# A change to a kernel

A Trainium2 kernel in raw Bass. Each change is traced through the code before it is run; then its result is given, and at the end why.

## The inputs

From the reference program:

~~~python
D_MODEL = 1024
BATCH = 1
SEQ = 512
DEPTH = 1
SB_HEADS = 8
SB_HEAD_DIM = 64
SB_WIDTH = SB_HEADS * SB_HEAD_DIM
SB_BLOCK = 128
GDN_HEADS = 4
GDN_HEAD_DIM = 128
GDN_WIDTH = GDN_HEADS * GDN_HEAD_DIM
GDN_CONV = 4
GDN_CHUNK = 64
D_MIX = SB_WIDTH + GDN_WIDTH
D_IN = 3 * SB_WIDTH + 4 * GDN_WIDTH + 2 * GDN_HEADS
PEER_HEADS = 8
PEER_NKEYS = 128
PEER_EXPERTS = PEER_NKEYS * PEER_NKEYS
PEER_DKEY = 256
PEER_HALF = PEER_DKEY // 2
PEER_TOPK = 16
PEER_TOKEN_BLOCK = 128
EPS = 1e-6
kernel_name = 'hybrid_stickbreak_gdn_peer'
_drawn_inputs = setup_inputs
def setup_inputs(seed: int = 0) -> dict:
    key = jax.random.key(seed)
    ks = jax.random.split(key, 17)
    f32 = jnp.float32
    L = DEPTH
    def nrm(k, shape, scale):
        return jax.random.normal(k, shape, f32) * scale
    def gain(k, shape):
        return 1.0 + 0.02 * jax.random.normal(k, shape, f32)
    dt = jnp.exp(jax.random.uniform(ks[8], (L, GDN_HEADS), f32, math.log(1e-3), math.log(1e-1)))
    return {
        'x': jax.random.normal(ks[0], (BATCH, SEQ, D_MODEL), f32),
        'norm1_g': gain(ks[1], (L, D_MODEL)),
        'w_in': nrm(ks[2], (L, D_MODEL, D_IN), D_MODEL ** -0.5),
        'sb_q_norm_g': gain(ks[3], (L, SB_HEAD_DIM)),
        'sb_k_norm_g': gain(ks[4], (L, SB_HEAD_DIM)),
        'sb_out_norm_g': gain(ks[5], (L, SB_HEAD_DIM)),
        'gdn_conv_w': nrm(ks[6], (L, GDN_CONV, 3 * GDN_WIDTH), GDN_CONV ** -0.5),
        'gdn_a_log': jnp.log(jax.random.uniform(ks[7], (L, GDN_HEADS), f32, 1.0, 16.0)),
        'gdn_dt_bias': dt + jnp.log(-jnp.expm1(-dt)),
        'gdn_out_norm_g': gain(ks[9], (L, GDN_HEAD_DIM)),
        'w_out': nrm(ks[10], (L, D_MIX, D_MODEL), D_MIX ** -0.5),
        'norm2_g': gain(ks[11], (L, D_MODEL)),
        'peer_w_q': nrm(ks[12], (L, D_MODEL, PEER_HEADS * PEER_DKEY), D_MODEL ** -0.5),
        'peer_keys1': nrm(ks[13], (L, PEER_HEADS, PEER_NKEYS, PEER_HALF), PEER_HALF ** -0.5),
        'peer_keys2': nrm(ks[14], (L, PEER_HEADS, PEER_NKEYS, PEER_HALF), PEER_HALF ** -0.5),
        'peer_u': nrm(ks[15], (L, PEER_EXPERTS, D_MODEL), D_MODEL ** -0.5),
        'peer_v': nrm(ks[16], (L, PEER_EXPERTS, D_MODEL), PEER_TOPK ** -0.5),
    }
def setup_inputs(seed=0):
    import zlib
    import numpy as np
    out = dict(_drawn_inputs(seed))
    spreads = {}
    factors = {'sb_q_norm_g': 5.552,
     'sb_k_norm_g': 6.448,
     'sb_out_norm_g': 3.399,
     'gdn_out_norm_g': 15.256,
     'norm2_g': 13.034}
    for name, (base, spread) in spreads.items():
        noise = np.random.default_rng([zlib.crc32(name.encode()), seed]).standard_normal(out[name].shape)
        drawn = base * np.exp(spread * noise) if base else spread * noise
        out[name] = __import__('jax').numpy.asarray(drawn.astype(out[name].dtype))
    for name, factor in factors.items():
        out[name] = (out[name] * factor).astype(out[name].dtype)
    return out
~~~

## The kernel

This version passes the check below. Parts that the changes do not touch are left out, as marked.

~~~python
import math
from contextlib import ExitStack
import concourse.bass as bass
from concourse import mybir
ALU = mybir.AluOpType
ACT = mybir.ActivationFunctionType
AX = mybir.AxisListType
F32 = mybir.dt.float32
I32 = mybir.dt.int32
U32 = mybir.dt.uint32
P = 128
D = 1024
T = 512
NT = T // P
DC = D // P
SBH, SBD = 8, 64
SBW = SBH * SBD
GH, GD = 4, 128
GW = GH * GD
CONV = 4
EPS = 1e-6
COL_GQ, COL_Z = 3 * SBW, 3 * SBW + 3 * GW
COL_AB = COL_Z + GW
PH, NKEYS, HALF, TOPK = 8, 128, 128, 16
NS = 2 * PH
SEL = PH * TOPK
# ... lines 27 to 30 left out
GT = 2
NG = NT // GT
TG = GT * P
BLOCK_COL = {"gq": COL_GQ, "gk": COL_GQ + GW, "gv": COL_GQ + 2 * GW, "z": COL_Z,
             "sq": 0, "sk": SBW, "sv": 2 * SBW}
CHANNELS = ("gq", "gk", "gv")
BLOCKS = [["gk", "gq", "gv", "z", "sk", "sq", "sv"], ["sk", "sq", "sv", "gk", "gq", "gv", "z"]]
WCOLS = 256
NBLK = 2 * len(BLOCKS[0])
NUNIT = 2 * NBLK
WRING = [3, 2]
AT_ONCE = [4, 2, 1, 1]
# ... lines 43 to 45 left out
UH = 2
UK = UH * TOPK
NQ = P // UK
UNITS = NT * PH // UH
# ... lines 50 to 56 stand in the diff
        out.append(m)
        want = len(extra) * (i + 1) // len(main)
        out += extra[j:want]
        j = want
    return out
# ... lines 62 to 68 left out
def recur(t):
    return [("nw", t, 0), ("vn", t, 0), ("os", t, 0), ("on", t, 0)]
def stick(tiles):
    steps = [(t, i) for t in tiles for i in range(SBH // AT_ONCE[t])]
    out = []
    for k in range(len(steps) + 2):
        if k < len(steps):
            out.append(("z",) + steps[k])
        if 1 <= k <= len(steps):
            out.append(("r",) + steps[k - 1])
        if k >= 2:
            out.append(("o",) + steps[k - 2])
    return out
def route(t):
    return [("h2T", t, 0), ("h2T", t, 1), ("q", t, 0), ("q", t, 1), ("s", t, 0), ("q", t, 2), ("s", t, 1),
            ("q", t, 3), ("s", t, 2), ("s", t, 3)]
def first_group():
    after = {0: [("ga", 0, 0)], 1: [("silu", 0, 0), ("ga", 0, 1)], 4: [("silu", 0, 3), ("ss", 0, 0)],
             5: [("silu", 0, 4), ("ga", 0, 2)], 8: [("silu", 0, 7), ("ss", 0, 1)],
             10: [("silu", 0, 9), ("qk", 0, 0), ("qk", 1, 0)], 13: [("mv", 0, 0)], 14: [("mv", 1, 0), ("mk", 0, 0)],
             15: [("mk", 1, 0)], 18: [("sn", 0, 1)], 19: [("sn", 1, 1)], 20: [("sback", 0, 1)],
             21: [("sback", 1, 1)], 22: [("sn", 0, 0)], 23: [("sn", 1, 0)], 24: [("sback", 0, 0)], 25: [("sback", 1, 0)]}
    head, late = [], []
    for u in range(NUNIT):
        at = head if u <= 5 else late
        at.append(("proj", 0, u))
        at += after[u] if u in after else [("silu", 0, u - 1)] if 1 <= u <= 12 else []
    chains = []
# ... lines 97 to 106 stand in the diff
             6: ("sn", 2, 0), 7: ("sn", 3, 0), 8: ("sback", 2, 0), 9: ("sback", 3, 0)}
    for u in range(12):
        out.append(("proj", 1, u))
        if u in norms:
            out.append(norms[u])
    out += stick([2, 3]) + [("osn", 2, 0), ("osn", 3, 0), ("ga", 1, 0)]
    for u in range(12, NUNIT):
        out.append(("proj", 1, u))
# ... lines 115 to 141 stand in the diff
    return at
def banks_of(step, turn):
    kind, t, i = step
    a, b = [(4, 5), (6, 7), (0, 1), (0, 1)][t]
    if kind in ("bc", "os") or kind == "y" and 1 <= i < NL - 1:
        return [a, b]
    if kind in ("kk", "x", "mk", "nw"):
        return [a]
    if kind in ("qk", "y", "mv", "vn"):
        return [b]
    if kind == "z":
# ... lines 153 to 170 stand in the diff
    BEFORE, AT = first_group(), places()
    ORDER = BEFORE + [step for n in sorted(AT) for step in AT[n]]
    USE, filled_so_far, turn = {}, [0] * 8, 0
    for step in ORDER:
        got = banks_of(step, turn)
        for slot, b in enumerate(got):
# ... lines 177 to 183 left out
    with ExitStack() as ctx:
# ... lines 185 to 188 left out
        arena = sb("arena", [P, 203 * KB])
        def at(kb, *shape):
            n = math.prod(shape)
            o = int(kb * KB)
            v = arena[:, o:o + n]
            if len(shape) == 2:
                v = v.rearrange("p (a b) -> p a b", a=shape[0])
            elif len(shape) == 3:
                v = v.rearrange("p (a b c) -> p a b c", a=shape[0], b=shape[1])
            return v
        xs = at(0, NT, D)
        S = at(189, GH, P)
# ... lines 201 to 205 left out
        wab = at(187.5, DC, 2 * GH)
# ... lines 207 to 211 left out
        wbuf = [[at(24 + 8 * i, DC, WCOLS) for i in range(3)], [at(146 + 8 * i, DC, WCOLS) for i in range(2)]]
# ... lines 213 to 218 left out
        ztok = [at(170, GT, GW), at(174, GT, GW)]
        stage = {"sk": [at(142.25, GT, SBW), at(174, GT, SBW)], "sq": [at(146.25, GT, SBW), at(178, GT, SBW)]}
# ... lines 221 to 229 stand in the diff
            return [at(k, GH, P) for k in (i0, i1, i2, i2)]
        decT, kbT, AT_, TI, XW = (of_tiles(48 + 2 * i, 58 + 2 * i, 138 + 2 * i) for i in range(5))
        TT, qdT, attnT, kd, kbe, vb, nwT = (of_tiles(96 + 2 * i, 80 + 2 * i, 148 + 2 * i) for i in range(7))
        nv = of_tiles(110, 94, 182)
        og_sq = [at(k, GW) for k in (8, 12, 184, 184)]
# ... lines 235 to 241 stand in the diff
        UB, VB = 8, 8
        v_row = [at(16 + 4 * i, D) for i in range(VB)]
        u_row = [at(48 + 4 * i, D) for i in range(UB)]
        zrows = [at(80, UK * ZG), at(84.5, UK * ZG)]
        eid = [at(89 + 0.5 * i, SEL).bitcast(U32) for i in range(2)]
        gates = [at(90 + 0.5 * i, SEL) for i in range(2)]
# ... lines 248 to 257 left out
        g2b = at(106, D)
        qs = [at(110, NS, P), at(122, NS, P)]
        h2T = at(118, DC, P)
        iota = sb("iota", [P, TOPK])
        ident = sb("ident", [P, P])
# ... lines 263 to 272 left out
        st = sb("st", [P, 4, 32])
# ... lines 274 to 277 left out
        psum = ctx.enter_context(nc.psum_tensor("psum", [P, 8, 512], F32))
        bank = [psum[:, i] for i in range(8)]
# ... lines 280 to 282 left out
        w_block_in = [[sem(f"w{g}{i}_in") for i in range(WRING[g])] for g in range(NG)]
        x_in = [sem(f"x{t}_in") for t in range(NT)]
        res_in = [sem(f"res{t}_in") for t in range(NT)]
        bank_full = [sem(f"bank{b}_full") for b in range(8)]
        bank_read = [sem(f"bank{b}_read") for b in range(8)]
# ... lines 288 to 294 left out
        def filled(kind, t, i=0, slot=0):
            b, n = USE[kind, t, i, slot]
            return bank_full[b], n
        def read(kind, t, i=0, slot=0):
            b, n = USE[kind, t, i, slot]
            return bank_read[b], n
        def bank_for(kind, t, i=0, slot=0):
# ... lines 302 to 309 left out
        block = ctx.enter_context(nc.Block())
# ... lines 311 to 321 stand in the diff
                w_block(0, b)
            for b in range(WRING[0], NBLK):
                w_block(0, b)
                if b == WRING[0]:
                    sp.wait_ge(*filled("ht", 0, DC - 1))
# ... lines 327 to 350 stand in the diff
            for b in range(NBLK):
                w_block(1, b)
# ... lines 353 to 369 stand in the diff
                for q in range(NQ):
                    sp.dma_start(out_d[q * UK:(q + 1) * UK, i], xs[q::NQ, i]).then_inc(s["stored"], 16)
            sp.wait_ge(s["stored"], 16 * NQ * NT)
        @block.gpsimd
        def _(pool):
# ... lines 375 to 379 left out
            tri(ident[:], ones[:], ALU.is_equal, 0, 1, -1, 0.0).then_inc(s["ident_rdy"], 1)
# ... lines 381 to 411 left out
            def gather_u(i, c):
                n = i * SEL + c
                if c % TOPK == 0:
                    pool.wait_ge(s["eid_rdy"], i * PH + c // TOPK + 1)
# ... lines 416 to 429 left out
            pool.wait_ge(*filled("wo", 1, 1))
            for n in range(NT * SEL + UK):
                k, j = divmod(n, UK)
                if n < NT * SEL:
                    gather_u(*divmod(n, SEL))
                if n == UK // 2:
                    pool.wait_ge(s["h2p_rdy"], 1)
                    pool.wait_ge(*filled("h2T", 0, 1))
                    pool.memset(zrows[0], 0.0)
                    pool.memset(zrows[1], 0.0).then_inc(s["z_clear"], 1)
                if k == 1 and j == 0:
                    pool.wait_ge(*filled("q", 1, 3))
# ... lines 442 to 444 left out
        def _(pe):
# ... lines 446 to 450 left out
            def project(g, u):
                name, part, k = unit(g, u)
                slot, b = u // 2 % WRING[g], u // 2
                ps = claim("proj", g, u)
                if k == 0:
                    pe.wait_ge(w_block_in[g][slot], 16 * (b // WRING[g] + 1))
# ... lines 457 to 464 left out
                mm.then_inc(filled("proj", g, u)[0], 1)
            def gate_steps(g, i):
                if i == 0:
                    ps = claim("ga", g, 0)
                    pe.wait_ge(s["wab_in"], 16)
# ... lines 470 to 608 left out
            def step_(kind, t, i):
# ... lines 610 to 619 left out
                elif kind == "ss":
# ... lines 621 to 626 left out
                    mm.then_inc(filled("ss", t, i)[0], 1)
                elif kind == "sback":
# ... lines 629 to 633 left out
                    mm.then_inc(filled("sback", t, i)[0], 1)
                elif kind in ("z", "r", "o"):
                    attention(kind, t, i)
                elif kind == "mix":
# ... lines 638 to 640 left out
                    else:
                        pe.wait_ge(s["on_rdy"], t + 1)
# ... lines 643 to 645 left out
                    mm.then_inc(filled("mix", t, i)[0], 1)
                elif kind == "wo":
                    ps = claim("wo", t, i)
                    for a in range(2):
                        pe.wait_ge(*read("mix", t, a))
                    if i == 0:
                        pe.wait_ge(s["wout_in"], 16 * DC * (t // GT + 1))
                    for c in range(DC):
                        mm = pe.matmul(ps, mixT[t][:, c], w_out_s[t // GT][c][:, i * 512:(i + 1) * 512], start=c == 0, stop=c == DC - 1)
                    mm.then_inc(filled("wo", t, i)[0], 1)
                elif kind == "h2T":
                    ps = claim("h2T", t, i)
                    pe.wait_ge(s["h2_rdy"], t + 1)
                    for c in range(4):
                        mm = pe.transpose(ps[:, c * P:(c + 1) * P], h2[t][:, (4 * i + c) * P:(4 * i + c + 1) * P], ident[:])
                    mm.then_inc(filled("h2T", t, i)[0], 1)
                elif kind == "q":
                    ps = claim("q", t, i)
                    if i == 0:
                        pe.wait_ge(s["wq_in"], 16 * DC * (t // GT + 1))
                        for a in range(2):
                            pe.wait_ge(*read("h2T", t, a))
# ... lines 668 to 672 left out
                elif kind == "s":
                    ps = claim("s", t, i)
                    pe.wait_ge(*read("q", t, i))
                    pe.wait_ge(s["keys_in"], 16 * (t // GT + 1))
# ... lines 677 to 683 stand in the diff
                if j == 0:
                    if k % (SEL // UK) == 0:
# ... lines 686 to 690 left out
                        for half in range(2):
                            pe.wait_ge(*read("wo", i, half))
# ... lines 693 to 711 left out
            for n in range(NT * SEL + UK):
                for step in AT.get(n, []):
                    step_(*step)
                k, j = divmod(n, UK)
                if k >= 1 and j % NQ == NQ - 1:
                    rows(k - 1, j - NQ + 1)
# ... lines 718 to 724 stand in the diff
                    (ggc[:], gdn_out_norm_g[0].rearrange("(p o) -> p o", o=1))]
            for i, g in enumerate((sb_q_norm_g, sb_k_norm_g, sb_out_norm_g)):
                for half in range(2):
                    pars.append((sgc[half * SBD:(half + 1) * SBD, i:i + 1], g[0].rearrange("(p o) -> p o", o=1)))
            for dst, src in pars:
                act.dma_start(dst, src).then_inc(s["par_in"], 16)
            act.wait_ge(s["g1_in"], 16)
            def gate_steps(g, i):
# ... lines 733 to 738 stand in the diff
                    act.activation(gt2[:, tiles], gt2[:, tiles], ACT.Exp)
                    act.activation(gt3[:, tiles], ab[:, tiles, GH:], ACT.Exp, scale=-1.0)
                    act.drain()
# ... lines 742 to 747 stand in the diff
                    act.activation(ekd[:, tiles], sums[:, 1], ACT.Exp)
# ... lines 749 to 751 left out
            def projected(g, u):
                name, part, k = unit(g, u)
                ps = bank_for("proj", g, u)[:, 0:TG]
                act.wait_ge(*filled("proj", g, u))
                if name in CHANNELS:
# ... lines 757 to 759 left out
                    ins = act.copy(raw[g][n % 2][:, CONV - 1:], ps)
                elif name == "z":
                    ins = act.activation(ztok[g][:, k, part * WCOLS:(part + 1) * WCOLS], ps, ACT.Silu)
                else:
                    dst = sv[g] if name == "sv" else stage[name][g]
                    ins = act.copy(dst[:, k, part * WCOLS:(part + 1) * WCOLS], ps)
                ins.then_inc(read("proj", g, u)[0], 1)
            def silu(g, u):
                name, part, k = unit(g, u)
                n = UNITS_DONE.index(("proj", g, u))
                act.wait_ge(s["conv_done"], n + 1)
                dst = {"gk": gkT, "gq": gqT, "gv": gvT}[name][g][:, 2 * part + k]
                act.activation(dst, conv[g][n % 2], ACT.Silu).then_inc(s["silu_done"], 1)
            def attention(kind, t, i):
                n, g = STICKS.index((t, i)), t // GT
# ... lines 775 to 780 stand in the diff
                    act.activation(e, bank_for("z", t, i)[:, 0:width], ACT.Abs)
# ... lines 782 to 785 left out
                elif kind == "r":
# ... lines 787 to 789 left out
                    act.activation(wts[g][n % 2][:, 0:width], bank_for("z", t, i)[:, 0:width], ACT.Exp).then_inc(read("z", t, i)[0], 1)
# ... lines 791 to 795 left out
            def step_(kind, t, i):
# ... lines 797 to 809 left out
                elif kind == "ss":
                    act.drain()
                    if i:
                        act.wait_ge(*filled("ss", t, 0))
# ... lines 814 to 820 left out
                elif kind == "sback":
                    act.wait_ge(*filled("sback", t, i))
                    act.activation((skT if i else sqT)[g][:, :, t % GT * P:(t % GT + 1) * P], heads(bank_for("sback", t, i)), ACT.Copy,
                                   scale=sgc[:, i:i + 1]).then_inc(read("sback", t, i)[0], 1)
                elif kind in ("z", "r", "o"):
                    attention(kind, t, i)
                elif kind == "bc":
# ... lines 828 to 832 left out
                    for h in range(GH):
                        ins = act.activation(decT[t][:, h], decT[t][:, h], ACT.Exp, bias=ngc[:, t, h:h + 1])
                    ins.then_inc(s["dec_rdy"], 1)
                elif kind == "mk":
# ... lines 837 to 839 left out
                    for h in range(GH):
                        act.activation(kd[t][:, h], ps[:, h], ACT.Copy, scale=ekd[:, t, h:h + 1])
                        ins = act.activation(kbe[t][:, h], ps[:, h], ACT.Copy, scale=nbe[:, t, h:h + 1])
                    ins.then_inc(read("mk", t)[0], 1)
                elif kind == "mv":
                    act.wait_ge(s["gate_dve"], 3 * g + 2)
                    act.wait_ge(*filled("mv", t))
                    for h in range(GH):
                        ins = act.activation(vb[t][:, h], heads(bank_for("mv", t))[:, h], ACT.Copy, scale=beta[:, t, h:h + 1])
# ... lines 849 to 852 left out
                elif kind == "os":
# ... lines 854 to 857 left out
                    act.copy(og[g][:, t % GT], bank_for("os", t)).then_inc(read("os", t)[0], 1)
                elif kind == "osn":
# ... lines 860 to 862 left out
                    act.activation(osb_sq[t], osb[g][:, t % GT], ACT.Square).then_inc(s["osq_rdy"], 1)
                elif kind == "mix":
                    act.wait_ge(*filled("mix", t, i))
                    if t == 3 and i == 0:
                        act.wait_ge(*filled("wo", 2, 1))
                    gain = ggc[:] if i else sgc[:, 2:3]
                    act.activation(mixT[t][:, 4 * i:4 * i + 4], heads(bank_for("mix", t, i)), ACT.Copy, scale=gain
                                   ).then_inc(read("mix", t, i)[0], 1)
                elif kind == "h2T":
                    act.wait_ge(*filled("h2T", t, i))
                    if t and i == 0:
                        act.wait_ge(*filled("q", t - 1, 3))
                    act.copy(h2T[:, 4 * i:4 * i + 4], heads(bank_for("h2T", t, i))).then_inc(read("h2T", t, i)[0], 1)
                elif kind == "q":
                    act.wait_ge(*filled("q", t, i))
                    if t >= 2:
                        act.wait_ge(s["picked"], (t - 1) * PH)
                    act.copy(qs[t % 2][:, 4 * i:4 * i + 4], heads(bank_for("q", t, i))).then_inc(read("q", t, i)[0], 1)
                elif kind == "s":
                    act.wait_ge(*filled("s", t, i))
                    act.copy(qs[t % 2][:, 4 * i:4 * i + 4], heads(bank_for("s", t, i))).then_inc(read("s", t, i)[0], 1)
# ... lines 884 to 889 left out
            def finish(i):
                act.wait_ge(s["v_free"], SEL * (i + 1))
                for half in range(2):
                    ins = act.copy(xs[:, i, half * 512:(half + 1) * 512], bank[6 + half])
                ins.then_inc(s["y_out"], 1)
            def load_h2(i):
                act.wait_ge(s["h2_rdy"], i + 1)
                if i:
                    act.wait_ge(s["u_free"], i * SEL)
                else:
                    for b in (4, 5):
                        act.wait_ge(bank_read[b], BEFORE_USES[b])
                for half in range(2):
                    ins = act.copy(bank[4 + half], h2[i][:, half * 512:(half + 1) * 512])
                ins.then_inc(s["h2p_rdy"], 1)
            def gelu(k):
                c = slice(k % (SEL // UK) * UK, (k % (SEL // UK) + 1) * UK)
                act.wait_ge(s["dots_rdy"], k + 1)
                act.activation(gel[:, c], dots[:, c], ACT.Gelu).then_inc(s["gel_rdy"], 1)
            for step in BEFORE:
                step_(*step)
            for n in range(NT * SEL + 1):
                i, c = divmod(n, SEL)
                if i and c == 0 and i < NT:
# ... lines 914 to 919 stand in the diff
                    soft(SOFT[n])
                for step in AT.get(n, []):
                    step_(*step)
            finish(NT - 1)
        @block.vector
        def _(dve):
# ... lines 926 to 941 left out
            def scale_x(g):
# ... lines 943 to 950 left out
                dve.tensor_scalar(xn[g][:, 1], xn[g][:, 1], sc[:, 1:2], None, ALU.mult).then_inc(s["xn_rdy"], 1)
            def conv_unit(g, u):
                name, part, k = unit(g, u)
# ... lines 954 to 959 left out
                dve.wait_ge(*read("proj", g, u))
# ... lines 961 to 967 left out
                for j in range(1, CONV):
                    dve.drain()
                    ins = dve.scalar_tensor_tensor(c, r[:, j:j + TG], w[:, j:j + 1], c, ALU.mult, ALU.add)
# ... lines 971 to 1008 left out
                dve.tensor_copy(st[:, 3, 0:n], bank_for("ss", g, i)[:, 0:n]).then_inc(read("ss", g, i)[0], 1)
# ... lines 1010 to 1018 left out
            def norm_heads(v, sq, extra):
                ss, rs = st[:, 3, 0:SBH], st[:, 0, 0:SBH]
# ... lines 1021 to 1037 left out
            def delta(kind, t, i):
# ... lines 1039 to 1046 left out
                    dve.tensor_tensor(decT[t], heads(bank_for("bc", t)), causal_add[:].unsqueeze(1).to_broadcast([P, GH, P]), ALU.add
                                      ).then_inc(read("bc", t)[0], 1)
                    dve.wait_ge(s["silu_done"], 12 * g + 4)
                    dve.wait_ge(*filled("bc", t, 0, 1))
                    dve.tensor_tensor(kbT[t], gkT[g][:, :, tile_], heads(bank_for("bc", t, 0, 1)), ALU.mult
                                      ).then_inc(read("bc", t, 0, 1)[0], 1)
# ... lines 1053 to 1055 left out
                    dve.tensor_tensor(AT_[t], heads(bank_for("kk", t)), decT[t], ALU.mult).then_inc(read("kk", t)[0], 1)
                elif kind == "qk":
# ... lines 1058 to 1060 left out
                    dve.tensor_tensor(attnT[t], heads(bank_for("qk", t)), decT[t], ALU.mult).then_inc(read("qk", t)[0], 1)
# ... lines 1062 to 1077 left out
                elif kind == "os":
                    dve.wait_ge(*filled("os", t, 0, 1))
# ... lines 1080 to 1082 left out
                    dve.tensor_tensor(S, S, heads(bank_for("os", t, 0, 1)), ALU.add).then_inc(read("os", t, 0, 1)[0], 1)
                    dve.drain()
                    dve.engine_nop().then_inc(s["s_rdy"], 1)
                elif kind == "on":
                    ss, rs = st[:, 3, 0:GH], st[:, 0, 0:GH]
                    dve.wait_ge(*read("os", t))
                    dve.wait_ge(s["rs_rdy"], 2 * g + 2)
                    for u in range(unit_of(g, "z", 0, 0), unit_of(g, "z", 1, 1) + 1):
                        dve.wait_ge(*read("proj", g, u))
# ... lines 1092 to 1099 left out
                    for h in range(GH):
                        c = slice(h * GD, (h + 1) * GD)
                        ins = dve.scalar_tensor_tensor(og[g][:, t % GT, c], og[g][:, t % GT, c], rs[:, h:h + 1], ztok[g][:, t % GT, c],
                                                       ALU.mult, ALU.mult)
                    ins.then_inc(s["on_rdy"], 1)
            def norm2(t):
                xt = xs[:, t]
                if t >= 2:
                    dve.wait_ge(s["h2p_rdy"], t)
                    dve.wait_ge(*filled("h2T", t - 1, 1))
                if t == 0:
                    dve.wait_ge(s["g2_in"], 16)
                dve.drain()
                dve.tensor_tensor_reduce(h2[t], xt, xt, 1.0, 0.0, ALU.mult, ALU.add, st[:, 3, 0:1])
                dve.drain()
                rsqrt(st[:, 0, 0:1], st[:, 3, 0:1], 1.0 / D, EPS)
                dve.scalar_tensor_tensor(h2[t], xt, st[:, 0, 0:1], g2b, ALU.mult, ALU.mult).then_inc(s["h2_rdy"], 1)
            def step_(kind, t, i):
                g = t // GT
                if kind == "ht" and i == 0:
                    scale_x(t)
                elif kind == "proj" and unit(t, i)[0] in CHANNELS:
# ... lines 1122 to 1131 left out
                elif kind == "osn":
                    dve.wait_ge(s["osq_rdy"], t + 1)
                    norm_heads(osb[g][:, t % GT], osb_sq[t], 1.0).then_inc(s["osn_rdy"], 1)
                elif kind == "wo":
                    dve.wait_ge(*filled("wo", t, i))
                    dve.wait_ge(res_in[t], 16)
                    xv = xs[:, t, i * 512:(i + 1) * 512]
# ... lines 1139 to 1144 stand in the diff
            def top16(out, idx, vals, left):
                for o, i_, v, l_ in zip(out, idx, vals, left):
# ... lines 1147 to 1153 left out
                    dve.max(o[:, 8:16], l_)
                dve.drain()
# ... lines 1156 to 1170 stand in the diff
                top16([best], [pos], [cand], [crest])
                dve.drain()
# ... lines 1173 to 1178 stand in the diff
                for e, q in ((eq1, pos1), (eq2, pos2)):
                    dve.tensor_tensor(e, q.unsqueeze(2).to_broadcast([P, TOPK, TOPK]), idb16, ALU.is_equal)
                dve.drain()
                for e, a in ((eq1, 0), (eq2, 1)):
                    dve.tensor_tensor(e, e, topi[:, a].unsqueeze(1).to_broadcast([P, TOPK, TOPK]), ALU.mult)
                dve.drain()
                dve.tensor_reduce(id1, eq1, AX.X, ALU.add)
                dve.tensor_reduce(id2, eq2, AX.X, ALU.add)
                dve.drain()
                dve.scalar_tensor_tensor(into_id[:, c], id1, float(NKEYS), id2, ALU.mult, ALU.add).then_inc(s["eid_rdy"], 1)
                if h % UH == UH - 1:
                    k = (t * PH + h) // UH
                    if k >= 2 * PH // UH:
# ... lines 1192 to 1197 stand in the diff
                dve.wait_ge(s["e_out"], k + 1)
                dve.tensor_reduce(esum[:, 0:UH], v, AX.X, ALU.add)
                dve.drain()
                dve.reciprocal(erec[:, 0:UH], esum[:, 0:UH])
# ... lines 1202 to 1213 left out
                dve.tensor_tensor(zrows[k % 2].rearrange("p (g x) -> p g x", x=ZG)[:, :, 0:NQ].rearrange("p (a b) x -> p a b x", a=NQ),
                                  wT.rearrange("p (a b) -> p a b", a=NQ).unsqueeze(3).to_broadcast([P, NQ, UK // NQ, NQ]),
                                  quarter.unsqueeze(1).unsqueeze(1).to_broadcast([P, NQ, UK // NQ, NQ]),
                                  ALU.mult).then_inc(s["z_rdy"], 1)
# ... lines 1218 to 1224 stand in the diff
                if i and c == 0:
                    dve.wait_ge(s["h2p_rdy"], i + 1)
                dve.wait_ge(u_in[n % UB], 16 * (n // UB + 1))
                dve.tensor_tensor_reduce(u_row[n % UB], u_row[n % UB], h2p, 1.0, 0.0, ALU.mult, ALU.add,
                                         dots[:, c:c + 1]).then_inc(s["u_free"], 1)
                if c % UK == UK - 1:
                    dve.drain()
# ... lines 1232 to 1239 stand in the diff
_OUTS = ((1, T, D), "float32")
def kernel(**inputs):
    import numpy as _np
    import concourse.bacc as _bacc
# ... lines 1244 to 1256 stand in the diff
        args.append(nc.dram_tensor(f"in_{name}", v.shape, _mybir.dt.from_np(v.dtype), kind="ExternalInput").ap())
    out = nc.dram_tensor("out_0", _OUTS[0], _mybir.dt.from_np(_np.dtype(_OUTS[1])), kind="ExternalOutput").ap()
    layer_kernel(nc, *args, out)
    r = _run(nc, [arrays], core_ids=[0])
    return r.results[0]["out_0"]
~~~

## The check

Each version is built for the chip and then run in the instruction-level simulator with its race detector on. The run must end, and the outputs must be finite and agree with the reference within bounds. A version can fail by a data race, a semaphore race, a deadlock, NaN or inf, wrong values, a read of memory that it has not written, or a refusal by the build. The simulator fills memory that was never written with NaN and refuses most reads of bytes that still belong to an earlier tile. The race detector takes semaphore waits and drains, with what follows from them, as order. Queue order serves between TensorE's matmuls and transposes, except in the row-tile case below; on another engine it does not order a compute instruction's write after an earlier compute instruction's read, whatever the distance. It also counts as data races, when nothing orders them, two engines on one PSUM bank and 32-partition quadrant, reads included; two matmuls from different row tiles of one tiling mode into one bank and quadrant; and two Pool instructions in which different Q7 cores both read or both write the same 16 partitions, the cores being counted from each operand's start partition. A wait on an engine's compute instruction covers its earlier compute instructions. Most reads of SBUF or PSUM bytes last written under another tensor's name are refused, padding included.

## Change 1, to the kernel above

~~~diff
--- before.py
+++ after.py
@@ -50,7 +50,9 @@
 ZG, ZW = 36, 32
 CHOOSE_AT, CHOOSE_EVERY = SEL - 15, 14
 CHOSEN = {max((i - 1) * SEL + CHOOSE_AT + CHOOSE_EVERY * h, h): (i, h) for i in range(NT) for h in range(PH)}
-SOFT = {n + 1: (i * PH + h) // UH for n, (i, h) in CHOSEN.items() if h % UH == UH - 1}
+PARTS = 3
+PART_AT = {n + part: (i, h, part) for n, (i, h) in CHOSEN.items() for part in range(PARTS)}
+SOFT = {n + 2: (i * PH + h) // UH for n, (i, h) in CHOSEN.items() if h % UH == UH - 1}
 def spread(main, extra):
     out, j = [], 0
     for i, m in enumerate(main):
@@ -97,10 +99,14 @@
     for a, b in zip(inverse(0), inverse(1)):
         chains += [a, b]
     out = [("ht", 0, i) for i in range(DC)] + head + spread(late, chains)
-    out += spread(stick([0, 1]), recur(0) + recur(1))
-    out += [("osn", 0, 0), ("mix", 0, 0), ("mix", 0, 1), ("osn", 1, 0), ("wo", 0, 0), ("wo", 0, 1), ("n2", 0, 0)]
-    out += [("mix", 1, 0), ("mix", 1, 1), ("wo", 1, 0)] + route(0)[:2] + [("wo", 1, 1), ("n2", 1, 0)]
-    return out + route(0)[2:] + route(1)
+    out += [("z", 0, 0), ("z", 0, 1), ("nw", 0, 0), ("r", 0, 0), ("vn", 0, 0), ("r", 0, 1), ("o", 0, 0), ("os", 0, 0),
+            ("o", 0, 1), ("on", 0, 0), ("osn", 0, 0), ("z", 1, 0), ("z", 1, 1), ("nw", 1, 0), ("mix", 0, 1),
+            ("r", 1, 0), ("vn", 1, 0), ("mix", 0, 0), ("r", 1, 1), ("o", 1, 0), ("wo", 0, 0), ("z", 1, 2), ("o", 1, 1),
+            ("wo", 0, 1), ("n2", 0, 0), ("z", 1, 3), ("r", 1, 2), ("os", 1, 0), ("r", 1, 3), ("o", 1, 2), ("o", 1, 3)]
+    out += route(0)[:2] + [("on", 1, 0), ("osn", 1, 0), ("q", 0, 0), ("mix", 1, 1), ("mix", 1, 0), ("s", 0, 0), ("wo", 1, 0),
+                           ("choose", 0, 0), ("wo", 1, 1), ("n2", 1, 0), ("q", 0, 1), ("s", 0, 1), ("q", 0, 2), ("s", 0, 2),
+                           ("q", 0, 3), ("s", 0, 3)]
+    return out + route(1)
 def second_group():
     out = [("ht", 1, i) for i in range(DC)]
     norms = {2: ("sn", 2, 1), 3: ("sn", 3, 1), 4: ("sback", 2, 1), 5: ("sback", 3, 1),
@@ -115,27 +121,27 @@
         if 13 <= u <= 24:
             out.append(("silu", 1, u - 1))
         out += {13: [("ga", 1, 1)], 16: [("ss", 1, 0)], 17: [("ga", 1, 2)], 20: [("ss", 1, 1)]}.get(u, [])
+    mixed = [[("mix", t, 0), ("mix", t, 1), ("wo", t, 0), ("wo", t, 1)] for t in (2, 3)]
     for t in (2, 3):
         steps = inverse(t)
-        out += steps[:2] + [("qk", t, 0)] + steps[2:8] + [("mv", t, 0)] + steps[8:12] + [("mk", t, 0)] + steps[12:]
+        out += steps[:2] + [("qk", t, 0), ("mv", t, 0), ("mk", t, 0)] + steps[2:10]
+        out += steps[10:] if t == 2 else spread(steps[10:], mixed[0])
         out += recur(t)
-    out += [("mix", 2, 0), ("mix", 2, 1), ("wo", 2, 0), ("wo", 2, 1)]
-    out += [("mix", 3, 0), ("mix", 3, 1), ("wo", 3, 0), ("wo", 3, 1)]
+    out += mixed[1]
     cost = {"ht": 0.4, "proj": 1.5, "silu": 0.0, "ga": 0.5, "ss": 0.7, "sn": 0.9, "sback": 0.6, "o": 0.5, "bc": 1.2,
             "kk": 0.8, "qk": 0.8, "mk": 0.6, "mv": 0.6, "nw": 0.8, "os": 1.2, "on": 1.2, "mix": 0.6, "wo": 2.2}
     return [(step, cost.get(step[0], 1.0)) for step in out]
-BEGIN, END = 27, 205
+BEGIN, END = 25, 207
 def places():
     at = {}
     steps = second_group()
-    free = [n for n in range(BEGIN, END) if n not in CHOSEN]
     total, done = sum(c for _, c in steps), 0.0
     for step, c in steps:
-        at.setdefault(free[int(done / total * len(free))], []).append(step)
+        at.setdefault(BEGIN + int(done / total * (END - BEGIN)), []).append(step)
         done += c
     at.setdefault(END + 1, []).append(("n2", 2, 0))
     for j, step in enumerate(route(2)):
-        at.setdefault(END + 7 + 2 * j, []).append(step)
+        at.setdefault(END + 9 + 3 * j, []).append(step)
     at.setdefault(2 * SEL + 64, []).append(("n2", 3, 0))
     for j, step in enumerate(route(3)):
         at.setdefault(2 * SEL + 86 + 2 * j, []).append(step)
@@ -153,18 +159,19 @@
         return [i % 2 + (0 if t < GT else 2)]
     if kind == "o":
         return [i % 2 + (2 if t < GT else 0)]
-    if kind in ("h2T", "q", "s") or kind in ("mix", "wo") and t < GT:
+    if kind in ("mix", "wo") and t < GT:
+        return [(a, b)[i]]
+    if kind in ("h2T", "q", "s"):
         return [turn % 4]
     if kind in ("mix", "wo") or kind == "sback" and t >= GT:
         return [2 + turn % 2]
     if kind in ("ht", "proj", "ss", "sback") or kind == "ga" and i != 1:
         return [turn % 4 if t == 0 or kind == "sback" else 2 + turn % 2]
     return []
-def layer_kernel(nc, x, norm1_g, w_in, sb_q_norm_g, sb_k_norm_g, sb_out_norm_g, gdn_conv_w, gdn_a_log,
+def layer_kernel(nc, x, norm1_g, w_in, w_ab, sb_q_norm_g, sb_k_norm_g, sb_out_norm_g, gdn_conv_w, gdn_a_log,
                  gdn_dt_bias, gdn_out_norm_g, w_out, norm2_g, peer_w_q, keys_t, peer_u, peer_v, out):
     x_d = x[0].rearrange("(t p) d -> p t d", p=P)
     out_d = out[0].rearrange("(t p) d -> p t d", p=P)
-    w_in_d = w_in[0].rearrange("(c p) n -> p c n", p=P)
     w_out_d = w_out[0].rearrange("(c p) n -> p c n", p=P)
     w_q_d = peer_w_q[0].rearrange("(c p) n -> p c n", p=P)
     u_d, v_d = peer_u[0], peer_v[0]
@@ -221,9 +228,9 @@
         squares = [at(150.25, SBW), at(182, SBW)]
         gsq = [at(152.25, GH, TG), at(178, GH, TG)]
         sqT = [at(174, SBH // 2, TG), at(170, SBH // 2, TG)]
-        ez = [[at(68, 512), at(70, 512)], [at(174, 512), at(176, 512)]]
-        sp_ = [[at(72, 512), at(74, 512)], [at(178, 512), at(180, 512)]]
-        wts = [[at(76, 512), at(78, 512)], [at(182, 512), at(184, 512)]]
+        ez = [[at(126, 512), at(128, 512)], [at(174, 512), at(176, 512)]]
+        sp_ = [[at(130, 512), at(132, 512)], [at(178, 512), at(180, 512)]]
+        wts = [[at(134, 512), at(136, 512)], [at(182, 512), at(184, 512)]]
         osb = [at(178, GT, SBW), at(130, GT, SBW)]
         og = [at(182, GT, GW), at(134, GT, GW)]
         def of_tiles(i0, i1, i2):
@@ -235,7 +242,7 @@
         osb_sq = [at(k, SBW) for k in (10, 14, 184, 184)]
         mixT = [at(k, DC, P) for k in (8, 12, 118, 118)]
         h2 = [at(k, D) for k in (80, 102, 102, 102)]
-        w_out_s = [[at(48 + 4 * c, D) for c in range(DC)], [at(170 + 4 * c, D) for c in range(DC)]]
+        w_out_s = [[at(48 + 4 * c, D) for c in range(DC)], [at(k, D) for k in (194.5, 198.5, 178, 110, 114, 162, 166, 170)]]
         w_q_s = [[at(16 + 8 * c if c < 4 else 138 + 8 * (c - 4), NS * HALF) for c in range(DC)],
                  [at(138 + 8 * c, NS * HALF) for c in range(DC)]]
         keysT = at(130, NS, NKEYS)
@@ -311,11 +318,11 @@
         @block.sync
         def _(sp):
             def w_block(g, b):
-                c0 = BLOCK_COL[BLOCKS[g][b // 2]] + (b % 2) * WCOLS
+                block_ = BLOCK_COL[BLOCKS[g][b // 2]] // WCOLS + b % 2
                 slot = b % WRING[g]
                 if b >= WRING[g]:
                     sp.wait_ge(*filled("proj", g, 2 * (b - WRING[g]) + 1))
-                sp.dma_start(wbuf[g][slot], w_in_d[:, :, c0:c0 + WCOLS]).then_inc(w_block_in[g][slot], 16)
+                sp.dma_start(wbuf[g][slot], w_in[block_]).then_inc(w_block_in[g][slot], 16)
             for t in range(GT):
                 sp.dma_start(xn[0][:, t], x_d[:, t]).then_inc(x_in[t], 16)
             for b in range(WRING[0]):
@@ -327,24 +334,23 @@
                     sp.wait_ge(*filled("ht", 0, DC - 2))
                     for t in range(GT):
                         sp.dma_start(xs[:, t], x_d[:, t]).then_inc(res_in[t], 16)
-            sp.dma_start(keysT, keys_t[0].rearrange("a d n -> d a n")).then_inc(s["keys_in"], 16)
-            sp.wait_ge(*filled("proj", 0, NUNIT - 1))
-            for c in range(4):
-                sp.dma_start(w_q_s[0][c], w_q_d[:, c]).then_inc(s["wq_in"], 16)
-            sp.wait_ge(*filled("sback", 1, 0))
-            for c in range(4, DC):
-                sp.dma_start(w_q_s[0][c], w_q_d[:, c]).then_inc(s["wq_in"], 16)
+            for c in range(5, DC):
+                sp.dma_start(w_out_s[0][c], w_out_d[:, c]).then_inc(s["wout_in"], 16)
             sp.wait_ge(*filled("y", 0, NL - 1))
             sp.wait_ge(*filled("y", 1, NL - 1))
             for t in range(GT):
                 sp.wait_ge(*read("qk", t))
+            for c in range(5):
+                sp.dma_start(w_out_s[0][c], w_out_d[:, c]).then_inc(s["wout_in"], 16)
+            sp.wait_ge(*filled("proj", 0, NUNIT - 1))
+            sp.wait_ge(*filled("sback", 1, 0))
             for c in range(DC):
-                if c == 5:
-                    for i in range(SBH // AT_ONCE[1]):
-                        sp.wait_ge(*filled("o", 1, i))
-                sp.dma_start(w_out_s[0][c], w_out_d[:, c]).then_inc(s["wout_in"], 16)
+                sp.dma_start(w_q_s[0][c], w_q_d[:, c]).then_inc(s["wq_in"], 16)
             sp.wait_ge(*filled("os", 0))
             sp.dma_start(g2b, norm2_g[0].partition_broadcast(P)).then_inc(s["g2_in"], 16)
+            for i in range(SBH // AT_ONCE[1]):
+                sp.wait_ge(*filled("o", 1, i))
+            sp.dma_start(keysT, keys_t[0].rearrange("a d n -> d a n")).then_inc(s["keys_in"], 16)
             sp.wait_ge(*filled("q", 1, 3))
             for t in range(GT, NT):
                 sp.dma_start(xn[1][:, t - GT], x_d[:, t]).then_inc(x_in[t], 16)
@@ -353,17 +359,27 @@
                 if b == 4:
                     for t in range(GT, NT):
                         sp.dma_start(xs[:, t], x_d[:, t]).then_inc(res_in[t], 16)
+            for i in (SBH // AT_ONCE[3] - 2, SBH // AT_ONCE[3] - 1):
+                sp.wait_ge(*filled("o", 3, i))
+            sp.wait_ge(*filled("ss", 1, 1))
+            for c in range(5):
+                if c == 3:
+                    sp.wait_ge(s["picked"], PH)
+                sp.dma_start(w_out_s[1][c], w_out_d[:, c]).then_inc(s["wout_in"], 16)
+            sp.wait_ge(*filled("mk", 3))
+            sp.wait_ge(*filled("mv", 3))
+            sp.wait_ge(*read("qk", 3))
+            for c in range(5, DC):
+                sp.dma_start(w_out_s[1][c], w_out_d[:, c]).then_inc(s["wout_in"], 16)
             sp.wait_ge(*filled("os", 3))
             sp.wait_ge(*read("os", 3, 0, 1))
-            for c in range(4):
+            sp.wait_ge(s["on_rdy"], NT)
+            for c in (0, 1, 2, 6):
                 sp.dma_start(w_q_s[1][c], w_q_d[:, c]).then_inc(s["wq_in"], 16)
-            sp.wait_ge(s["on_rdy"], NT)
-            for c in range(DC):
-                sp.dma_start(w_out_s[1][c], w_out_d[:, c]).then_inc(s["wout_in"], 16)
             sp.wait_ge(*filled("mix", 3, 1))
             sp.dma_start(keysT, keys_t[0].rearrange("a d n -> d a n")).then_inc(s["keys_in"], 16)
             sp.wait_ge(*filled("wo", 3, 1))
-            for c in range(4, DC):
+            for c in (3, 4, 5, 7):
                 sp.dma_start(w_q_s[1][c], w_q_d[:, c]).then_inc(s["wq_in"], 16)
             for i in range(NT):
                 sp.wait_ge(s["y_out"], i + 1)
@@ -677,7 +693,7 @@
                     for j in range(4 * i, 4 * i + 4):
                         mm = pe.matmul(ps[:, j % 4 * NKEYS:(j % 4 + 1) * NKEYS], qs[t % 2][:, j], keysT[:, j], start=True, stop=True)
                     mm.then_inc(filled("s", t, i)[0], 1)
-                else:
+                elif kind in ("bc", "kk", "qk", "x", "y", "mk", "mv", "nw", "vn", "os"):
                     delta(kind, t, i)
             def rows(k, j):
                 i = k * UK // SEL
@@ -718,7 +734,7 @@
         @block.scalar
         def _(act):
             act.dma_start(g1c[:], norm1_g).then_inc(s["g1_in"], 16)
-            act.dma_start(wab, w_in_d[:, :, COL_AB:COL_AB + 2 * GH]).then_inc(s["wab_in"], 16)
+            act.dma_start(wab, w_ab).then_inc(s["wab_in"], 16)
             pars = [(cwc[:], gdn_conv_w),
                     (abc[:, 0:GH], gdn_a_log[0].partition_broadcast(P)),
                     (abc[:, GH:2 * GH], gdn_dt_bias[0].partition_broadcast(P)),
@@ -733,6 +749,7 @@
                 tiles = of(g)
                 if i == 1:
                     act.wait_ge(s["par_in"], 16 * len(pars))
+                    act.preload_act_table_set("natural_log_exp_and_others")
                     if g == 0:
                         act.activation(ea, abc[:, 0:GH], ACT.Exp)
                     act.wait_ge(s["gate_dve"], 3 * g + 1)
@@ -742,6 +759,7 @@
                     act.activation(gt2[:, tiles], gt2[:, tiles], ACT.Ln, bias=1.0).then_inc(s["gate_act"], 1)
                 elif i == 2:
                     act.wait_ge(*filled("ga", g, 2))
+                    act.preload_act_table_set("natural_log_exp_and_others")
                     sums = bank_for("ga", g, 2)[:, 0:3 * GT * GH].rearrange("p (a t h) -> p a t h", a=3, t=GT)
                     act.mul(ngc[:, tiles], sums[:, 0], -1.0)
                     act.activation(egc[:, tiles], sums[:, 0], ACT.Exp)
@@ -775,6 +793,8 @@
                 width = (t + 1) * AT_ONCE[t] * P
                 if kind == "z":
                     e = ez[g][n % 2][:, 0:width]
+                    if n == 0:
+                        act.preload_act_table_set("natural_log_exp_and_others")
                     act.wait_ge(*filled("z", t, i))
                     if n >= 2:
                         act.wait_ge(s["sp_rdy"], n - 1)
@@ -914,6 +934,7 @@
                     load_h2(i)
                 if n and n % UK == 0:
                     gelu(n // UK - 1)
+                    act.preload_act_table_set("natural_log_exp_and_others")
                 if i and c == UK:
                     finish(i - 1)
                 if n in SOFT:
@@ -1139,6 +1160,9 @@
                     dve.tensor_tensor(xv, xv, bank_for("wo", t, i), ALU.add).then_inc(read("wo", t, i)[0], 1)
                 elif kind == "n2":
                     norm2(t)
+                elif kind == "choose":
+                    for part in range(PARTS):
+                        choose(0, 0, part)
                 elif kind in ("bc", "kk", "qk", "x", "y", "os", "on"):
                     delta(kind, t, i)
             idb16 = iota[:].unsqueeze(1).to_broadcast([P, TOPK, TOPK])
@@ -1156,15 +1180,17 @@
                 for o, i_, v, l_ in zip(out, idx, vals, left):
                     ins = dve.max_index(i_[:, 8:16], o[:, 8:16], l_)
                 return ins
-            def choose(t, h):
-                c = slice(h * TOPK, (h + 1) * TOPK)
-                into_id, into_gate = eid[t % 2], gates[t % 2]
+            def choose_pairs(t, h):
                 dve.wait_ge(*read("s", t, h // 2))
                 dve.drain()
                 sc_ = [qs[t % 2][:, 2 * h + a] for a in range(2)]
                 top16([top[:, 0], top[:, 1]], [topi[:, 0], topi[:, 1]], sc_, [rest[:, 0], rest[:, 1]])
                 dve.drain()
                 dve.engine_nop().then_inc(s["picked"], 1)
+            def choose_best(t, h):
+                c = slice(h * TOPK, (h + 1) * TOPK)
+                into_gate = gates[t % 2]
+                dve.drain()
                 dve.tensor_tensor(cand.rearrange("p (a b) -> p a b", a=TOPK), top[:, 0].unsqueeze(2).to_broadcast([P, TOPK, TOPK]),
                                   top[:, 1].unsqueeze(1).to_broadcast([P, TOPK, TOPK]), ALU.add)
                 dve.drain()
@@ -1173,6 +1199,10 @@
                 ins = dve.tensor_scalar(into_gate[:, c], best, best[:, 0:1], None, ALU.subtract)
                 if h % UH == UH - 1:
                     ins.then_inc(s["best_rdy"], 1)
+            def choose_rows(t, h):
+                c = slice(h * TOPK, (h + 1) * TOPK)
+                into_id = eid[t % 2]
+                dve.drain()
                 dve.tensor_scalar(pos1, pos, 4, None, ALU.logical_shift_right)
                 dve.tensor_scalar(pos2, pos, TOPK - 1, None, ALU.bitwise_and)
                 dve.drain()
@@ -1192,6 +1222,13 @@
                         dve.wait_ge(s["v_free"], (k - 2 * PH // UH + 1) * UK)
                     dve.drain()
                     dve.transpose(eidT[k % (2 * PH // UH)], into_id[:, (h - UH + 1) * TOPK:(h + 1) * TOPK]).then_inc(s["eidT_rdy"], 1)
+            def choose(t, h, part):
+                if part == 0:
+                    choose_pairs(t, h)
+                elif part == 1:
+                    choose_best(t, h)
+                else:
+                    choose_rows(t, h)
             def weigh(k):
                 c = slice(k * UK % SEL, k * UK % SEL + UK)
                 v = gates[k * UK // SEL % 2][:, c].rearrange("p (h k) -> p h k", h=UH)
@@ -1218,7 +1255,6 @@
             dve.memset(S, 0.0).then_inc(s["s_rdy"], 1)
             for step in BEFORE:
                 step_(*step)
-            choose(0, 0)
             dve.wait_ge(s["h2p_rdy"], 1)
             for n in range(NT * SEL):
                 i, c = divmod(n, SEL)
@@ -1232,8 +1268,8 @@
                     dve.engine_nop().then_inc(s["dots_rdy"], 1)
                 for step in AT.get(n, []):
                     step_(*step)
-                if n in CHOSEN and n:
-                    choose(*CHOSEN[n])
+                if n in PART_AT and PART_AT[n][:2] != (0, 0):
+                    choose(*PART_AT[n])
                 if c % UK == 1 and n >= UK:
                     weigh(n // UK - 1)
             weigh(UNITS - 1)
@@ -1244,13 +1280,16 @@
     from concourse import mybir as _mybir
     from concourse.bass_utils import run_bass_kernel_spmd as _run
     a = {k: _np.asarray(v) for k, v in inputs.items()}
+    w = a["w_in"][0].reshape(DC, P, -1).transpose(1, 0, 2)
+    a["w_in"] = w[:, :, :COL_AB].reshape(P, DC, COL_AB // WCOLS, WCOLS).transpose(2, 0, 1, 3)
+    a["w_ab"] = w[:, :, COL_AB:]
     a["norm1_g"] = a["norm1_g"][0].reshape(DC, P).T
     a["gdn_conv_w"] = a["gdn_conv_w"][0].reshape(CONV, 3 * GH, P).transpose(2, 1, 0)
     keys = _np.stack([a.pop("peer_keys1")[0], a.pop("peer_keys2")[0]], 1)
     a["keys_t"] = keys.reshape(1, NS, NKEYS, HALF).transpose(0, 1, 3, 2)
     nc = _bacc.Bacc("TRN2", target_bir_lowering=False, num_devices=1)
     arrays, args = {}, []
-    for name in ("x", "norm1_g", "w_in", "sb_q_norm_g", "sb_k_norm_g", "sb_out_norm_g", "gdn_conv_w", "gdn_a_log",
+    for name in ("x", "norm1_g", "w_in", "w_ab", "sb_q_norm_g", "sb_k_norm_g", "sb_out_norm_g", "gdn_conv_w", "gdn_a_log",
                  "gdn_dt_bias", "gdn_out_norm_g", "w_out", "norm2_g", "peer_w_q", "keys_t", "peer_u", "peer_v"):
         v = _np.ascontiguousarray(a[name])
         arrays[f"in_{name}"] = v
~~~

### Trace

1. The diff in order:
   - `PART_AT` splits a choose into three trips, and `SOFT` moves to n+2.
   - `first_group` interleaves attention, recurrence, `mix`, `wo`, `n2` and routing by hand. `mix(t,1)` now precedes `mix(t,0)`, and `n2(0)` precedes `os(1)`.
   - `second_group` and `places` are re-timed: `BEGIN, END = 25, 207`, with routes at `END + 9 + 3 * j`.
   - `banks_of` gives `mix` and `wo` of t<2 the bank pair (a, b).
   - `w_in` is repacked and `w_ab` is new.
   - `ez`, `sp_`, `wts` of group 0 move from 68–80 to 126–138 KB.
   - `w_out_s[1]` gets scattered homes.
   - The SP loads are reordered (`wout_in`, `wq_in`, `keys_in`).
   - The PE catch-all becomes a list of kinds.
   - Four activation-table preloads are added.
   - DVE gets the `choose` step and its three parts.

2. Host packing. `COL_AB` = 1536 + 1536 + 512 = 3584, and 3584/256 = 14 blocks. `BLOCK_COL` values are multiples of 512, so `// WCOLS + b % 2` gives gq = 6, 7 and z = 12, 13. Each `w_in[block_]` is [128, 8, 256], which is the shape of `wbuf`. `w_ab` is [128, 8, 8], as is `wab`. This closes.

3. PE list: `choose` needs no PE work, and the ten listed kinds are those `delta` serves. `osn`, `on` and `n2` were handled or skipped on left-out lines. Nothing printed breaks.

4. Arena scale. `xs = at(0, NT, D)` is 4096 floats. With 1 KB = 256 floats it fills 0–16, tile t at 4t..4t+4. `w_out_s[1]` reaches 198.5 + 4 = 202.5, inside 203. S is 189–191, below 194.5. The left-out names near 191 cannot be summed.

5. Does loading `w_out_s[0][5..7]` at 68–80 still need the `o(1, *)` waits? `ez`, `sp_`, `wts` have left that range, and the per-tile buffers end at 66 + 2 = 68. Names on lines 213–218 are left out. Blocks 0..4 at 48–68 keep the waits on `y(0)`, `y(1)` and `read("qk")`. `wout_in` reaches 128 only with all eight loads, and PE waits `16 * DC` = 128. `keysT` at 130–146 covers the new `sp_` and `wts`, but its load follows the `filled("o", 1, i)` waits. This closes on the printed lines.

6. Mix order, tile 0. New list: `("on", 0, 0), ("osn", 0, 0), ("z", 1, 0), ("z", 1, 1), ("nw", 1, 0), ("mix", 0, 1), ... ("mix", 0, 0)`. Buffers:
   - `mixT[0] = at(8, DC, P)` covers 8–12, and `[:, 4:8]` is 10–12.
   - `osb_sq[0] = at(10, SBW)` is 512 floats, 10–12. These are the same bytes.
   - ACT writes `osb_sq[0]` by Square with `osq_rdy`.
   - DVE waits `osq_rdy >= 1` and reads it in `norm_heads(..., osb_sq[t], 1.0).then_inc(s["osn_rdy"], 1)`.

7. What orders ACT's `mix(0,1)` write after that DVE read? ACT waits only `filled("mix", 0, 1)`. On PE, the printed branch of `mix` is `else: pe.wait_ge(s["on_rdy"], t + 1)`. The three lines before it are left out; the `else` requires an `if` whose body is the other half's wait. `on_rdy` = 1 comes from DVE's `on(0)`, which stands before `osn(0)` on DVE, so it does not cover the later read.

8. Could another path carry it?
   - `mix(0,1)` now takes bank b = 5. Its earlier users are `vn(0)` and `os(0)` slot 1, whose DVE reader also precedes `on(0)`.
   - ACT's `z(1,0)` and `z(1,1)` have n = 2 and 3 and wait `sp_rdy >= 1` and `>= 2`, both from the sticks of tile 0, before `osn(0)`.
   - `z(1,*)` reuses banks 0 and 1, freed by ACT's Exp in `r(0,*)`.
   - `nw(1)` uses bank 6, and its operands were built earlier. Part of its wait code is left out.
   
   The old order had `mix(0,0)` first, so ACT had already passed the `osn` result before writing 10–12. That cover has gone. The DVE read and the ACT write of 10–12 have no visible order.

9. Tile 1 for comparison: `on(1)`, `osn(1)`, `q(0,0)`, `mix(1,1)`, `mix(1,0)`. `osb_sq[1]` is 14–16 and `mixT[1][:, 4:8]` is 14–16. `q(0,0)` depends on ACT reads of `h2T` only. This is the same hole.

10. `n2(0)` before `os(1)`. `h2[0] = at(80, D)` is 80–84. For tile 1 the second argument 80 + 2i gives `TT[1]` 80–82 and `qdT[1]` 82–84. In the old order every recurrence step preceded `n2(0)`. Now the list runs `("wo", 0, 1), ("n2", 0, 0), ("z", 1, 3), ("r", 1, 2), ("os", 1, 0)`. `os` fills two banks: slot 0 is the output copied to `og`, and slot 1 is added to S. `qdT` is the decayed query, which by its name feeds that output; the PE lines are left out. DVE's `norm2(0)` writes 80–84 with waits only for `g2_in` and `wo(0)`, while PE's `os(1)` read comes later in PE order. If the read is there, it is either unordered with that write or sees norm2 data.

11. Choose split. Part 0 at n, part 1 at n+1, part 2 at n+2, with `SOFT` at n+2. CHOSEN entries are 14 apart (the first tile's are at 0..7). For tile 0, key h at n = h makes parts of neighbouring heads overlap if keys stay unique: `max(-128 + 113 + 14h, h)` gives 0, 1, 13, 27. Key 0 is skipped, since `choose` ran in BEFORE, and 1, 2, 3 end before 13. No scratch is shared across two open heads.

12. `choose(0,0)` in BEFORE waits `read("s", 0, 0)`. ACT's `s(0,0)` comes before it, and its copy waits for PE, which needs the keys, so no cycle appears. The keys load waits for `o(1,*)`, which precede `s(0,0)` on PE.

13. Weighing. The bytes at 10–12 KB are read by DVE and overwritten by ACT with no wait covering the read, on every run as the detector sees it. The same holds at 14–16 KB. The clash at 80–84 KB is a second fault that could show as wrong numbers, and it comes later. The Trainium skill's architecture page says engines run in parallel and synchronize only through semaphores, so list order between DVE and ACT gives nothing. The forecast is a data race.

Verdict before the run: it fails with a data race (chance of passing: 8 in 100).

### Result

The version failed with a data race.

~~~text
RaceCondition: Single-core race (core 0)
WRITE(arena) without proper synchronization with prior op READ(arena) which is DVE instruction #269, but this WRITE is only synchronized with DVE instructions through #268.
Prior Instruction I-10149 : DVE TensorReduce out=[dt.float32@st_set+96:[[128, 128], [1, 8]]] in=[dt.float32@arena_set+2560:[[51968, 128], [64, 8], [1, 64]]] op=AluOpType.add axis=AxisListType.X 
Current Instruction I-8922 : ACT Activation wait:S[bank5_full]>=13 out=[dt.float32@arena_set+2560:[[51968, 128], [1, 512]]] in=[dt.float32@psum_set+2560:[[4096, 128], [1, 512]], 0, dt.float32@ggc_set:[[1, 128], [1, 1]], 0] func=ActivationFunctionType.Copy  update:S[bank5_read]++1
~~~

## Trying a fix

Steps 6 to 9 found it: offset 2560 is 10 KB, the DVE `osb_sq[0]` read (#269) under ACT's `mix(0,1)` write at `bank5_full` 13. ACT must wait `osn_rdy`, for both tiles. Step 10's likely clash needs `n2(0)` after `os(1)`, with an explicit wait.

~~~diff
--- before.py
+++ after.py
@@ -103,5 +103,5 @@
             ("o", 0, 1), ("on", 0, 0), ("osn", 0, 0), ("z", 1, 0), ("z", 1, 1), ("nw", 1, 0), ("mix", 0, 1),
             ("r", 1, 0), ("vn", 1, 0), ("mix", 0, 0), ("r", 1, 1), ("o", 1, 0), ("wo", 0, 0), ("z", 1, 2), ("o", 1, 1),
-            ("wo", 0, 1), ("n2", 0, 0), ("z", 1, 3), ("r", 1, 2), ("os", 1, 0), ("r", 1, 3), ("o", 1, 2), ("o", 1, 3)]
+            ("wo", 0, 1), ("z", 1, 3), ("r", 1, 2), ("os", 1, 0), ("n2", 0, 0), ("r", 1, 3), ("o", 1, 2), ("o", 1, 3)]
     out += route(0)[:2] + [("on", 1, 0), ("osn", 1, 0), ("q", 0, 0), ("mix", 1, 1), ("mix", 1, 0), ("s", 0, 0), ("wo", 1, 0),
                            ("choose", 0, 0), ("wo", 1, 1), ("n2", 1, 0), ("q", 0, 1), ("s", 0, 1), ("q", 0, 2), ("s", 0, 2),
@@ -886,4 +886,5 @@
                     if t == 3 and i == 0:
                         act.wait_ge(*filled("wo", 2, 1))
+                    act.wait_ge(s["osn_rdy"], t + 1)
                     gain = ggc[:] if i else sgc[:, 2:3]
                     act.activation(mixT[t][:, 4 * i:4 * i + 4], heads(bank_for("mix", t, i)), ACT.Copy, scale=gain
@@ -1131,4 +1132,5 @@
                 if t == 0:
                     dve.wait_ge(s["g2_in"], 16)
+                    dve.wait_ge(*filled("os", 1))
                 dve.drain()
                 dve.tensor_tensor_reduce(h2[t], xt, xt, 1.0, 0.0, ALU.mult, ALU.add, st[:, 3, 0:1])
~~~

`osn_rdy` follows the DVE reads of `osb_sq[t]`, so ACT's writes at 10–12 and 14–16 KB are ordered. Each `osn` precedes its `mix` in the list, so no cycle arises. `n2(0)` now follows PE's `os(1)`, and `n2` claims no bank. The remaining risk is a later fault that the first hid: the new early `w_out_s[0]` loads at 68–80 KB, or the scattered `w_out_s[1]` homes, against buffers on left-out lines. Chance of passing: 60 in 100.

The patched version passed the check.

The run confirms that the patched version is clean in the simulator; it was not run on a chip. The `osn_rdy` wait cures the reported fault, which is tile 0's, and orders the same overlap of tile 1. For tiles 2 and 3, where `mix` 0 still comes first, it likely adds nothing. The later `n2(0)` and its wait rest on a guess at left-out PE lines, and no run tested them alone. They give up the change's place for `n2(0)` before `os(1)`. DVE's own `os(1)` step, which now stands before `n2(0)`, already waits `filled("os", 1, 0, 1)`, so the explicit wait may add nothing; that turns on the order of the two fills on PE, which is left out.

## Why change 1 failed

In the kernel before the change, `("mix", 0, 0)` came first. Its PE wait, likely on `osn_rdy` (line left out), put the DVE read before both of ACT's writes. The deciding rule is the check's, and the Trainium skill's architecture page gives its ground: engines synchronize only through semaphores. A chip may be harmed too, since an early write would corrupt the sums of squares; not run.

The trace in hindsight. The forecast was right. Steps 6 to 8 decided it, with the reported buffers and bank; step 7 inferred the other half's wait from left-out lines.

Step 5 is false in "`keysT` at 130–146": `NS * NKEYS` is 2048 floats, 8 KB, so it ends at 138; it still covers `sp_[0]` and `wts[0]`. Step 8 names only the last two of bank 5's earlier users: by `banks_of`, `bc`, `qk`, `y` and `mv` of tile 0 used it too, all before `on(0)`, so its conclusion stands. Step 9 is false in "`q(0,0)` depends on ACT reads of `h2T` only": it also waits `s["wq_in"]`. Step 10 is false in "waits only for `g2_in` and `wo(0)`": DVE has also waited `res_in[0]`. Step 11 is false in "the first tile's are at 0..7" and "14 apart": they are 0, 1, 13, 27, up to 83.

The failing run settles tile 0's race. Tile 1's was not reported, though the printed lines show the same overlap. The clash of `h2[0]` at 80–84 with `qdT[1]` at 82–84 was not reported either and rests on left-out PE lines; the patched version orders both, and its pass does not show that the second was real.

To carry over. When a change reorders steps that reuse scratch bytes, check for each overwrite that some chain of waits or drains puts it after the last read of the old contents. A wait carried by a step that used to come first no longer covers a write that has moved ahead of that step.
